# A change to a kernel

A Trainium2 kernel in Tile. Each change is traced through the code before it is run; then its result is given, and at the end why.

## The inputs

From the reference program:

~~~python
D_MODEL = 1024
BATCH = 1
SEQ = 512
DEPTH = 2
DEC_BATCH = 8
DEC_SEQ = 4
PAST_LEN = 1024
PAGE_SIZE = 128
WINDOW = 128
SWA_BLOCK = WINDOW
HD_A = 64
HQ_A = 8
HKV_A = 2
G_A = HQ_A // HKV_A
H_B = 4
DK_B = 64
DV_B = 128
GATE_RANK = 16
GATE_TAU = 16.0
GLA_CHUNK = 64
CONV_W = 3
D_FF = ((8 * D_MODEL // 3 + 127) // 128) * 128
N_EVEN = (DEPTH + 1) // 2
N_ODD = DEPTH // 2
EPS = 1e-6
SPLIT_EVEN = (HQ_A * HD_A, HKV_A * HD_A, HKV_A * HD_A, H_B * DK_B, H_B * DK_B, H_B * DV_B, H_B * DV_B, GATE_RANK)
D_IN_EVEN = sum(SPLIT_EVEN)
D_MIX_EVEN = HQ_A * HD_A + H_B * DV_B
kernel_name = "hybrid_swa_gla_shortconv_convffn_step"
_drawn_inputs = setup_inputs
def setup_inputs(seed: int = 0) -> dict:
    key = jax.random.key(seed)
    ks = jax.random.split(key, 24)
    f32 = jnp.float32
    D = D_MODEL
    F2 = 2 * D_FF
    def nrm(k, shape, scale):
        return jax.random.normal(k, shape, f32) * scale
    return {
        "x_prompt": nrm(ks[0], (BATCH, SEQ, D), 1.0),
        "x_sample": nrm(ks[1], (DEC_BATCH, DEC_SEQ, D), 1.0),
        "cache_swa_k": nrm(ks[2], (N_EVEN, DEC_BATCH, WINDOW, HKV_A, HD_A), 1.0),
        "cache_swa_v": nrm(ks[3], (N_EVEN, DEC_BATCH, WINDOW, HKV_A, HD_A), 1.0),
        "state_gla": nrm(ks[4], (N_EVEN, DEC_BATCH, H_B, DK_B, DV_B), 0.5),
        "state_conv": nrm(ks[5], (N_ODD, DEC_BATCH, CONV_W - 1, D), 1.0),
        "state_ffn": nrm(ks[6], (DEPTH, DEC_BATCH, CONV_W - 1, F2), 1.0),
        "norm_mix_pre": 1.0 + nrm(ks[7], (DEPTH, D), 0.05),
        "norm_mix_post": 1.0 + nrm(ks[8], (DEPTH, D), 0.05),
        "norm_ffn_pre": 1.0 + nrm(ks[9], (DEPTH, D), 0.05),
        "norm_ffn_post": 1.0 + nrm(ks[10], (DEPTH, D), 0.05),
        "w_in_even": nrm(ks[11], (N_EVEN, D, D_IN_EVEN), D ** -0.5),
        "w_gate_up": nrm(ks[12], (N_EVEN, GATE_RANK, H_B * DK_B), GATE_RANK ** -0.5),
        "b_gate": nrm(ks[13], (N_EVEN, H_B * DK_B), 0.1),
        "attn_sinks": nrm(ks[14], (N_EVEN, HQ_A), 0.5),
        "gla_norm": 1.0 + nrm(ks[15], (N_EVEN, H_B * DV_B), 0.05),
        "w_out_even": nrm(ks[16], (N_EVEN, D_MIX_EVEN, D), D_MIX_EVEN ** -0.5),
        "w_in_odd": nrm(ks[17], (N_ODD, D, 3 * D), D ** -0.5),
        "conv_w_odd": nrm(ks[18], (N_ODD, CONV_W, D), CONV_W ** -0.5),
        "w_out_odd": nrm(ks[19], (N_ODD, D, D), D ** -0.5),
        "ffn_up": nrm(ks[20], (DEPTH, D, F2), D ** -0.5),
        "ffn_conv_w": nrm(ks[21], (DEPTH, CONV_W, F2), CONV_W ** -0.5),
        "ffn_conv_b": nrm(ks[22], (DEPTH, F2), 0.02),
        "ffn_down": nrm(ks[23], (DEPTH, D_FF, D), D_FF ** -0.5),
    }
def setup_inputs(seed=0):
    import zlib
    import numpy as np
    out = dict(_drawn_inputs(seed))
    spreads = {}
    factors = {}
    for name, (base, spread) in spreads.items():
        noise = np.random.default_rng([zlib.crc32(name.encode()), seed]).standard_normal(out[name].shape)
        drawn = base * np.exp(spread * noise) if base else spread * noise
        out[name] = __import__('jax').numpy.asarray(drawn.astype(out[name].dtype))
    for name, factor in factors.items():
        out[name] = (out[name] * factor).astype(out[name].dtype)
    return out
~~~

## The kernel

This version passes the check below. Parts that the changes do not touch are left out, as marked.

~~~python
from contextlib import ExitStack
import numpy as np
import concourse.bacc as _bacc
import concourse.bass as bass
import concourse.tile as tile
from concourse import mybir
from concourse._compat import with_exitstack
from concourse.bass_utils import run_bass_kernel_spmd as _run
from concourse.masks import make_identity
F32 = mybir.dt.float32
F32R = mybir.dt.float32r
U32 = mybir.dt.uint32
# ... lines 13 to 15 left out
P = 128
D = 1024
NC = D // P
TP = 512
NB, NT = 8, 4
TS = NB * NT
T = TP + TS
HALF = ((0, 256), (256, 288))
W = 128
HD = 64
# ... lines 26 to 32 stand in the diff
AW = 568
SLOPES = [2.0 ** (-(i + 1)) for i in range(8)]
QA, KA, VA, QB, KB, VB, RB, GLR = 0, 512, 640, 768, 1024, 1280, 1792, 2304
def _constants():
# ... lines 37 to 40 left out
    ndist = np.where(ok, -dist, 2.0 * NEG).astype(np.float32)
    rows = np.arange(P)
    n4, h, t = rows // 32, (rows // 4) % 8, rows % 4
    sl = np.array(SLOPES)[h]
    dbias = np.full((P, 2, P + TS), NEG, np.float32)
# ... lines 46 to 52 left out
    hsel = (h[:, None] == np.arange(8)[None, :]).astype(np.float32)
# ... lines 54 to 69 left out
CA_N = 256 + 2 * (P + TS) + 16
CB_N = 10 * P + 32 * 2 + 8
# ... lines 72 to 111 left out
    conv_s,
    ffn_s,
):
# ... lines 115 to 124 stand in the diff
    uid = [0]
    def nm(s):
        uid[0] += 1
        return f"{s}{uid[0]}"
    def at(dt=F32, w=T, s="a"):
        return apool.tile([P, w], dt, tag="a", name=nm(s))
# ... lines 131 to 137 stand in the diff
        return hpool.tile([P, 288], F32, tag="h", name=nm("h"))
    def vt_(n, s="v"):
        return vpool.tile([P, n], F32, tag="v", name=nm(s))
    def bc_mid(ap2, n):
        return ap2.unsqueeze(1).to_broadcast([ap2.shape[0], n, ap2.shape[1]])
    ident = cpool.tile([P, P], F32, tag="ident", name="ident")
    make_identity(nc, ident)
    ones = cpool.tile([P, 1], F32, tag="ones", name="ones")
    V.memset(ones, 1.0)
    warm = cpool.tile([P, 1], F32, tag="warm", name="warm")
    S.activation(warm, ones, AF.Square)
    mhalf = cpool.tile([P, 8], F32, tag="mhalf", name="mhalf")
    V.memset(mhalf, -0.5)
# ... lines 151 to 200 stand in the diff
            ins.ins,
            first.ins.name,
            mybir.DependencyInfo(mybir.DependencyClass.NoSync, mybir.DependencyReason.DATA),
            reason="issue order",
        )
# ... lines 206 to 235 stand in the diff
        return [[(j, 0), (j, 1)] for j in range(j0, j0 + n)]
    def load_rows(parts):
        n = sum(r for _, r in parts)
        rows = tt(w=P, s="rows")
        k = 0
        for src, r in parts:
            nc.scalar.dma_start(rows[k : k + r, :], src)
            k += r
        return rows, n
    def to_cols(dst, rows, n):
        ps = pst()
        transpose(ps[:, :n], rows[:n, :])
        S.activation(dst, ps[:, :n], AF.Copy)
    def rstd_half(ss, bc, hf, lag=None):
        ps = pst()
        t0, n = HALF[hf]
        starts = (0, 128) if hf == 0 else (256, 384, T - P)
        k = len(starts)
        for i, s0 in enumerate(starts):
            ins = PE.matmul(ps[:, i : i + 1], lhsT=ss[:, s0 : s0 + P], rhs=ones, start=True, stop=True)
# ... lines 256 to 259 left out
        root = G.tensor_tensor(r[:, :k], r[:, :k], mhalf[:, :k], ALU.pow)
        pb = ps[:, 16 : 16 + n]
        for i, s0 in enumerate(starts):
            lhs = r[:, i : i + 1].to_broadcast([P, P])
            if i == 2:
                ins = PE.matmul(pb[:, 256:288], lhsT=lhs, rhs=ident[:, 96:128], start=True, stop=True)
            else:
                ins = PE.matmul(pb[:, i * P : (i + 1) * P], lhsT=lhs, rhs=ident, start=True, stop=True)
        if lag:
            fence(ins, lag[1])
        S.activation(bc[:, t0 : t0 + n], pb, AF.Copy)
# ... lines 271 to 335 stand in the diff
    def new_x():
        return [at(F32R, s="xh") for _ in range(NC)], [at(F32R, s="xl") for _ in range(NC)]
    def split(h, lo, src, sl, g=None):
        if g is None:
            S.activation(h, src, AF.Copy)
            V.tensor_tensor(lo, src, h.bitcast(F32), ALU.subtract)
        else:
            S.activation(h, src, AF.Copy, scale=g)
            V.scalar_tensor_tensor(lo, src, g, h.bitcast(F32), ALU.mult, ALU.subtract)
    def accum_sq(ss, src, c, sl, after=None):
        if c == 0:
            S.activation(ss[:, sl], src, AF.Square)
        else:
            q = ht()
            n = sl.stop - sl.start
            S.activation(q[:, :n], src, AF.Square)
            ins = (V if c == NC - 1 else G).tensor_tensor(ss[:, sl], ss[:, sl], q[:, :n], ALU.add)
            if after is not None and c < NC - 1:
                behind(ins, after)
    xh, xl = new_x()
    bc = at(s="bc")
    def x_chunk(c):
        xt = xts[c // 2]
        for hf in range(2):
            t0, n = HALF[hf]
# ... lines 361 to 367 stand in the diff
            split(xh[c][:, sl], xl[c][:, sl], ps[:, :n], sl, gcol(0, 0, c))
            V.tensor_copy(xres[c][:, sl], ps[:, :n])
    LAG_X = ((0.5, 2.0), (1.5, 3.0))
    xss = at(s="ss")
    def x_hook(kb):
        if kb == 0:
            x_chunk(0)
        for hf in range(2):
            t0, n = HALF[hf]
            accum_sq(xss, xres[kb][:, t0 : t0 + n], kb, slice(t0, t0 + n))
        if kb + 1 < NC:
            x_chunk(kb + 1)
# ... lines 380 to 393 left out
    class Post:
# ... lines 395 to 400 left out
        def ev(self, m, first=True, last=True):
            def f(hf, ps):
                t0, n = HALF[hf]
                sl = slice(t0, t0 + n)
                if first:
                    S.activation(self.m[m][:, sl], ps[:, :n], AF.Copy)
                else:
                    V.tensor_tensor(self.m[m][:, sl], self.m[m][:, sl], ps[:, :n], ALU.add)
                if last:
                    src = ps[:, :n] if first else self.m[m][:, sl]
                    self.square(self.cnt[hf], src, hf, sl)
                    self.collect(m, hf, sl)
                    self.cnt[hf] += 1
                    if self.cnt[hf] == NC:
                        self.finish(hf)
            return f
        def square(self, m, src, hf, sl):
            accum_sq(self.ss, src, m, sl)
        def collect(self, m, hf, sl):
            pass
        def finish(self, hf):
            root = rstd_half(self.ss, self.bc, hf, (3.0, 4.4) if hf == 0 else (5.0, 7.0))
            if hf == 0:
# ... lines 424 to 430 stand in the diff
                lo()
            self.next_norm(0, root)
            vhold[:] = [self.apply(1)]
            self.next_norm(1)
        def apply(self, hf):
            t0, n = HALF[hf]
            sl = slice(t0, t0 + n)
            self.later = []
            order = []
            def chain(ins):
                if order:
# ... lines 442 to 446 left out
            def add(c):
                x = xres[c][:, sl]
                chain(V.tensor_tensor(x, x, self.m[c][:, sl], ALU.add))
                if self.nk is not None:
                    S.activation(self.xh[c][:, sl], x, AF.Copy, scale=gcol(self.nk, self.nl, c))
            def low(c):
# ... lines 453 to 455 left out
                h, lo = self.xh[c][:, sl].bitcast(F32), self.xl[c][:, sl]
# ... lines 457 to 469 left out
        def next_norm(self, hf, after=None):
# ... lines 471 to 478 left out
    class Final(Post):
# ... lines 480 to 542 left out
        def finish(self, hf):
# ... lines 544 to 548 left out
            ps = pg.tile([P, 512], F32, tag="pg", name=nm("pt"))
# ... lines 550 to 554 left out
            step = V.tensor_scalar(r[:, :3], ps[:, :3], 1.0 / D, EPS, ALU.mult, ALU.add)
# ... lines 556 to 563 left out
            for g in range(2):
                for i, t0 in enumerate(self.BLOCKS):
                    y = self.x[i][g]
                    V.scalar_tensor_tensor(y, self.mt[i][g], r[:, i : i + 1], y, ALU.mult, ALU.add)
# ... lines 568 to 570 left out
            V.scalar_tensor_tensor(self.xs, ms[:, :256], r[:, 2:3], self.xs, ALU.mult, ALU.add)
            nc.scalar.dma_start(y_sample.rearrange("n t (q d) -> q (n t) d", q=4), self.xs)
    ALL8 = [[(j, 0)] for j in range(8)] + [[(j, 1)] for j in range(8)]
    LAST8 = seq(4) + [[(j, 0)] for j in range(4, 8)] + [[(j, 1)] for j in range(4, 8)]
    def even_mixer(xh, xl, bc, post):
# ... lines 576 to 597 stand in the diff
            V.tensor_tensor(tmp8, sink, hsel, ALU.mult)
            V.tensor_reduce(srow[:, 0:1], tmp8, AX.X, ALU.add)
            V.tensor_scalar(srow[:, 1:2], srow[:, 0:1], -1.0, None, ALU.mult)
            G.memset(wg[:64, :], 0.0)
# ... lines 602 to 608 stand in the diff
        def ev_to(get, scale=None, rows=P):
            def f(hf, ps):
                sl, n = sl_(hf)
                dst = get()
                if scale is None:
                    V.tensor_tensor(dst[:rows, sl], ps[:rows, :n], bc[:rows, sl], ALU.mult)
                else:
                    V.scalar_tensor_tensor(dst[:rows, sl], ps[:rows, :n], scale, bc[:rows, sl], ALU.mult, ALU.mult)
            return f
        raw = []
        def ev_raw(get, rows=P):
# ... lines 620 to 625 left out
        def ev_list(lst, i, scale=None):
# ... lines 627 to 652 left out
        st = {}
# ... lines 654 to 880 left out
        def head_out(o, m, t0):
# ... lines 882 to 885 left out
            if t0 == TP:
                p6 = pt.rearrange("p (a b i s t) -> p a b i s t", a=2, b=2, i=4, t=NT)
                for h in range(4):
# ... lines 889 to 897 left out
                    split(hh[:, d], hl[:, d], o2[:, s], None)
                return
            for h in range(4):
                hh, hl = ohl(4 + h)
                s = slice(h * m, h * m + m)
                d = slice(t0, t0 + m)
                V.tensor_tensor(o2[:, s], pt[:, s], sr[h][:, d], ALU.mult)
# ... lines 905 to 911 stand in the diff
            ps = pst()
            for hb in range(2):
                if j > 0:
                    PE.matmul(
                        ps[:, hb * 256 : hb * 256 + 256],
                        lhsT=st["qe%d" % hb][:, j * P : j * P + P],
# ... lines 918 to 921 left out
                for par in range(2):
                    h = 2 * hb + par
                    c0 = ((j % 2) * 2 + hb) * P
# ... lines 925 to 932 left out
            pS = pg.tile([P, 512], F32, tag="pg", name=nm("pS"))
            for hb in range(2):
                for par in range(2):
                    h = 2 * hb + par
                    c0 = (j % 2) * 256 + h * 64
# ... lines 938 to 958 left out
        def gla_sample():
            S0 = []
            for hb in range(2):
                for kk in range(2):
                    s0 = at(w=512, s="S0").rearrange("p (n e) -> p n e", n=4)
                    src = state_gla[0, 4 * kk : 4 * kk + 4, 2 * hb : 2 * hb + 2]
                    nc.sync.dma_start(s0, src.rearrange("n h d e -> (h d) n e"))
                    S0.append(s0)
            st["S0"] = S0
            vt, As, kd = st["vt"][4], st["As"], st["kd"][2]
# ... lines 969 to 975 stand in the diff
                G.memset(z[:TS, :], 0.0)
                zv = z[:TS, :].rearrange("p (r n s t) -> p r n s t", r=2, n=NB, t=NT)
                for par in range(2):
                    r = slice(64 * par, 64 * par + 64)
                    G.tensor_copy(
                        qv[r, :, par, :], st["qe%d" % hb][r, TP:T].rearrange("p (n t) -> p n t", t=NT)
                    )
                    c0 = par * 64 + hb * TS
                    G.tensor_copy(zv[:, par, :, par, :], As[:TS, c0 : c0 + TS].rearrange("p (n t) -> p n t", t=NT))
                qz.append(q)
                az.append(z)
            yield
            for a in range(2):
                for hb in range(2):
                    c0 = (2 * a + hb) * P
# ... lines 991 to 1156 left out
        def decode():
            KT = [tt(w=512, s="KT") for _ in range(2)]
            kc, vc = [], []
            for lst, src in ((kc, cache_k), (vc, cache_v)):
                for k in range(2):
                    c = at(w=512, s="kv").rearrange("p (n f) -> p n f", n=4)
                    nc.sync.dma_start(c, src[0, 4 * k : 4 * k + 4].rearrange("n w h d -> w n (h d)"))
                    lst.append(c)
            for k in range(2):
                ps = pst()
# ... lines 1167 to 1173 stand in the diff
                for kv in range(2):
                    r = slice(64 * kv, 64 * kv + 64)
                    G.tensor_copy(qz5[r, :, kv, c, :], qa[c][r, TP:T].rearrange("p (n t) -> p n t", t=4))
            yield
            ps = pst()
            K = P + TS
            for n in range(NB):
                r = slice(32 * (n % 4), 32 * (n % 4) + 32)
                c0 = (n // 4) * K
                ql = qz[:, n * 32 : n * 32 + 32]
# ... lines 1184 to 1188 left out
            s3 = s.rearrange("p (g s) -> p g s", g=2)
# ... lines 1190 to 1231 left out
        kb[0] = at(s="ev")
        jobs = [(8, xh, xl, ev_raw(lambda: kb[0])), (8, xh, xl, ev_raw(lambda: glrT, rows=64), True)]
# ... lines 1234 to 1241 left out
        def tick():
            for g in list(threads):
                if next(g, 1) is not None:
                    threads.remove(g)
        pace = [1.0, 0.0]
        def paced():
            pace[1] += pace[0]
            while pace[1] >= 1.0 - 1e-6:
                pace[1] -= 1.0
                tick()
        def step(n, rate=1.0, hook=None):
            js = jobs[pos[0] : pos[0] + n]
# ... lines 1254 to 1262 stand in the diff
        def gla():
            st["on"] = []
            yield from vtoks()
# ... lines 1266 to 1280 left out
        step(2, hook=x_hook)
        for hf in range(2):
# ... lines 1283 to 1312 left out
        def second():
            paced()
            groups[0] += 1
            if groups[0] >= 2:
                head(5)
            if groups[0] == 8:
                while g in threads:
                    if next(g, 1) is not None:
                        threads.remove(g)
                head(5)
                pace[0] = 0.75
            if groups[0] == 4:
                threads.append(decode())
# ... lines 1326 to 1332 left out
        def third():
# ... lines 1334 to 1339 left out
        run([(4, oh[:4], ol[:4], post.ev(m, False, True)) for m in range(8)], ALL8, tick=third)
    early = {}
    def ffn_rows(l):
        cw = cpool.tile([P, 2, 2 * C2], F32, tag="cw", name=nm("cw"))
        wr = ffn_conv_w[l].rearrange("i (c p) -> (i c) p", p=P)
        br = ffn_conv_b[l : l + 1].rearrange("e (c p) -> (e c) p", p=P)
# ... lines 1346 to 1362 stand in the diff
    def odd_rows():
        stT = cpool.tile([P, NB * 2 * 8], F32, tag="scT", name="scT")
        to_cols(stT, *load_rows([(state_conv[0].rearrange("n i (c p) -> (n i c) p", p=P), P)]))
        early["odd"] = stT
    def ffn(l, xh, xl, bc, post):
        cw, stT = early["ffn", l]
        def cv(i, c):
            return cw[:, i // 2, (i % 2) * C2 + c : (i % 2) * C2 + c + 1]
        stv = stT.rearrange("p (n i c) -> p n i c", n=NB, i=2)
        uc = kpool.tile([P, 18 * C2], F32, tag="k", name=nm("uc"))
        ucv = uc.rearrange("p (g i c) -> p g i c", g=9, i=2)
        us = {}
        gs = {}
        def smp(t):
# ... lines 1377 to 1421 stand in the diff
            c0 += n
            if last:
                out_states(uc, ffn_p[l, 0].rearrange("i (c p) -> (i c) p", p=P),
                           ffn_s[l].rearrange("n i (c p) -> (n i c) p", p=P), 2 * C2)
                if isinstance(post, Final):
# ... lines 1427 to 1433 stand in the diff
        for g in range(0, len(spans), 4):
            ps = pst()
            o = tt(w=512, s="so")
            for i, (r0, r1) in enumerate(spans[g : g + 4]):
                transpose(ps[: r1 - r0, i * P : i * P + P], uc[:, r0:r1])
            for i, (r0, r1) in enumerate(spans[g : g + 4]):
                c = slice(i * P, i * P + P)
                S.activation(o[: r1 - r0, c], ps[: r1 - r0, c], AF.Copy)
                if r0 == 0:
# ... lines 1443 to 1445 left out
    FIRST4 = [[(j, 0) for j in range(5)], [(j, 1) for j in range(3)]]
    FIRST4 += [[(j, 1)] for j in range(3, 5)]
    SPARE = [(j, 1) for j in range(1, 3)]
    def odd_mixer(xh, xl, bc, post):
        stT = early["odd"]
        stv = stT.rearrange("p (n i c) -> p n i c", n=NB, i=2)
        uc = cpool.tile([P, 18 * 8], F32, tag="ucc", name="ucc")
        ucv = uc.rearrange("p (g i c) -> p g i c", g=9, i=2)
# ... lines 1454 to 1459 left out
        def smp(t):
            return t[:, TP + 2 : TP + 2 + 6 * NB].rearrange("p (n k) -> p n k", k=6)
        def tv(t, t0=TP):
            return t[:, t0 : t0 + TS].rearrange("p (n t) -> p n t", t=NT)
# ... lines 1464 to 1466 left out
        def ev(kind, c):
            def f(hf, ps):
                t0, n = HALF[hf]
                sl = slice(t0, t0 + n)
                if kind == 0:
                    if hf == 0:
                        tmp["s", c] = tt(s="s1")
                        u = tt(w=AW, s="cu")
                        G.memset(u[:, 0:2], 0.0)
                        G.tensor_copy(smp(u)[:, :, 0:2], stv[:, :, :, c])
                        tmp["u", c] = u
                    V.tensor_tensor(tmp["s", c][:, sl], ps[:, :n], bc2[:, sl], ALU.mult)
                    return
                u = tmp["u", c]
                if kind == 1:
                    s1 = tmp["s", c]
                    if hf == 0:
                        tmp["y", c] = tt(w=AW, s="y")
                        V.tensor_tensor(u[:, 2:258], ps[:, 0:256], s1[:, 0:256], ALU.mult)
                    else:
                        V.tensor_tensor(u[:, 258:514], ps[:, 0:256], s1[:, 256:512], ALU.mult)
                        V.tensor_tensor(smp(u)[:, :, 2:6], tv(ps, 256), tv(s1), ALU.mult)
                        G.tensor_copy(
                            ucv[:, :, :, c], u[:, TP : TP + 54].rearrange("p (g k) -> p g k", k=6)[:, :, 0:2]
                        )
                    y = tmp["y", c]
                    a, e = (0, 256) if hf == 0 else (256, 560)
                    S.activation(y[:, a:e], u[:, a + 2 : e + 2], AF.Copy, scale=wc(2, c))
                    for i in (1, 0):
                        V.scalar_tensor_tensor(y[:, a:e], u[:, a + i : e + i], wc(i, c), y[:, a:e], ALU.mult, ALU.add)
                    V.tensor_tensor(y[:, a : a + 256], y[:, a : a + 256], bc[:, a : a + 256], ALU.mult)
                    if hf == 1:
                        V.tensor_tensor(smp(y)[:, :, 0:4], smp(y)[:, :, 0:4], tv(bc), ALU.mult)
                    return
                y = tmp["y", c]
                if hf == 0:
                    zh[c], zl[c] = at(F32R, s="zh"), at(F32R, s="zl")
                    tmp["z", c] = tt(s="z")
                z = tmp["z", c]
                V.tensor_tensor(z[:, t0 : t0 + 256], ps[:, 0:256], y[:, t0 : t0 + 256], ALU.mult)
                if hf == 1:
                    V.tensor_tensor(tv(z), tv(ps, 256), smp(y)[:, :, 0:4], ALU.mult)
                split(zh[c][:, sl], zl[c][:, sl], z[:, sl], None)
            return f
        jobs = []
# ... lines 1512 to 1517 left out
        run([(8, zh, zl, post.ev(m)) for m in range(8)], LAST8)
    p1 = Post(1, 0, 2, 0)
# ... lines 1520 to 1552 left out
_OUTS = {
    "y_prompt": (1, TP, D),
    "y_sample": (NB, NT, D),
# ... lines 1556 to 1559 left out
    "ffn_p": (2, 1, 2, 2 * F),
    "swa_k_s": (1, NB, W, 2, HD),
    "swa_v_s": (1, NB, W, 2, HD),
    "gla_s": (1, NB, 4, 64, P),
    "conv_s": (1, NB, 2, D),
# ... lines 1565 to 1571 stand in the diff
    for name, shape in _OUTS.items():
        aps.append(nc.dram_tensor(name, shape, F32, kind="ExternalOutput").ap())
    with tile.TileContext(nc, schedule_with_timeline_sim=True) as tc:
        tile_hybrid_step(tc, *aps)
    return nc
def kernel(**inputs):
    arrays = {n: np.ascontiguousarray(np.asarray(inputs[n])) for n in _INS}
    arrays["const_a"], arrays["const_b"] = _constants()
# ... lines 1580 to 1582 left out
~~~

## The check

Each version is built for the chip and then run in the instruction-level simulator with its race detector on. The run must end, and the outputs must be finite and agree with the reference within bounds. A version can fail by a data race, a semaphore race, a deadlock, NaN or inf, wrong values, a read of memory that it has not written, or a refusal by the build. The simulator fills memory that was never written with NaN and refuses most reads of bytes that still belong to an earlier tile. Tile gives a tile its slot at its first write; tiles of one tag take their slots in the order in which the code first writes them, while other ready work may be reordered; a deadlock over slots is found when the kernel is built.

## Change 1, to the kernel above

~~~diff
--- before.py
+++ after.py
@@ -26,7 +26,9 @@
 F = 2816
 FC = F // P
 C2 = 2 * FC
-PARTS = (5, 5, 4, 4, 4)
+PARTS = (4, 4, 4, 4, 4, 2)
+UN = 4 * P
+MID = T // 2
 GLV = (64, 32, 16, 8, 4, 2, 1)
 EPS = 1e-6
 NEG = -1e30
@@ -115,10 +117,10 @@
     nc = tc.nc
     V, S, G, PE = nc.vector, nc.scalar, nc.gpsimd, nc.tensor
     cpool = ctx.enter_context(tc.tile_pool(name="cpool", bufs=1))
-    apool = ctx.enter_context(tc.tile_pool(name="apool", bufs=40))
-    wpool = ctx.enter_context(tc.tile_pool(name="wpool", bufs=5))
+    apool = ctx.enter_context(tc.tile_pool(name="apool", bufs=47))
+    wpool = ctx.enter_context(tc.tile_pool(name="wpool", bufs=10))
     kpool = ctx.enter_context(tc.tile_pool(name="kpool", bufs=2))
-    hpool = ctx.enter_context(tc.tile_pool(name="hpool", bufs=3))
+    hpool = ctx.enter_context(tc.tile_pool(name="hpool", bufs=6))
     vpool = ctx.enter_context(tc.tile_pool(name="vpool", bufs=8))
     pg = ctx.enter_context(tc.tile_pool(name="pg", bufs=5, space=bass.MemoryType.PSUM))
     px = ctx.enter_context(tc.tile_pool(name="px", bufs=3, space=bass.MemoryType.PSUM))
@@ -131,7 +133,7 @@
     def tt(w=T, s="t"):
         return apool.tile([P, w], F32, tag="t", name=nm(s), bufs=10)
     def sm_(w=256, s="m"):
-        return apool.tile([P, w], F32, tag="m", name=nm(s), bufs=3)
+        return hpool.tile([P, w], F32, tag="h", name=nm(s))
     def pst(s="ps"):
         return px.tile([P, 512], F32, tag="px", name=nm(s))
     def ht():
@@ -151,50 +153,85 @@
     def transpose(out, in_):
         k = in_.shape[0]
         PE.transpose(out, in_, ident[:k, :k])
-    loaders = []
+    units = []
     wready = []
     hold = []
     vhold = []
+    def raw_tile():
+        return wpool.tile([P, UN], F32, tag="wr", name=nm("wr"), bufs=8)
     def prepare(upto, eng=V):
-        while len(wready) <= min(upto, len(loaders) - 1):
-            n, load = loaders[len(wready)]
-            wr = wpool.tile([P, 8 * P], F32, tag="wr", name=nm("wr"), bufs=2)
-            wl = wpool.tile([P, 8 * P], F32R, tag="wl", name=nm("wl"))
-            wh = wpool.tile([P, 8 * P], F32R, tag="wh", name=nm("wh"))
-            load(wr)
-            ins = S.activation(wh[:, :n], wr[:, :n], AF.Copy)
+        while len(wready) <= min(upto, len(units) - 1):
+            load = units[len(wready)]
+            src = load()
+            wl = wpool.tile([P, UN], F32R, tag="wl", name=nm("wl"))
+            wh = wpool.tile([P, UN], F32R, tag="wh", name=nm("wh"))
+            ins = S.activation(wh, src, AF.Copy)
+            in_turn("hi", ins)
             if hold:
                 behind(ins, hold[0])
-            ins = eng.tensor_tensor(wl[:, :n], wr[:, :n], wh[:, :n].bitcast(F32), ALU.subtract)
+            ins = eng.tensor_tensor(wl, src, wh.bitcast(F32), ALU.subtract)
+            in_turn("lo" if eng is V else "lo_g", ins)
             if vhold and eng is V:
                 behind(ins, vhold[0])
-            if load is load_glr:
-                wk, lk = (t.rearrange("p (k c) -> p k c", k=8) for t in (wh, wl))
+            if load in packed_units:
+                wk, lk = (t.rearrange("p (k c) -> p k c", k=4) for t in (wh, wl))
                 eng.tensor_copy(wk[:, :, 16:32], lk[:, :, 0:16])
             wready.append((wh, wl))
-    def cols(w, c0, r0=0, nkb=8):
-        n = 2 * P if nkb == 4 else P
-        def load(wr):
-            nc.sync.dma_start(
-                wr[:, : nkb * n].rearrange("p (k c) -> p k c", k=nkb),
-                w[r0 : r0 + nkb * P, c0 : c0 + n].rearrange("(k p) c -> p k c", p=P),
+    packed_units = []
+    turn = {}
+    def in_turn(what, ins):
+        if what in turn:
+            behind(ins, turn[what])
+        turn[what] = ins
+    def unit(w, r0, c0, nkb=4):
+        def load():
+            wr = raw_tile()
+            ins = nc.sync.dma_start(
+                wr.rearrange("p (k c) -> p k c", k=nkb),
+                w[r0 : r0 + nkb * P, c0 : c0 + UN // nkb].rearrange("(k p) c -> p k c", p=P),
             )
-        return (nkb * n, load)
+            in_turn("load", ins)
+            return wr
+        return load
+    def cols(w, c0):
+        return [unit(w, r0, c0) for r0 in (0, 4 * P)]
     def down(w, r0, nkb):
-        step = 2 if nkb == 4 else 1
-        return [cols(w, m * P, r0, nkb) for m in range(0, NC, step)]
+        if nkb == 8:
+            return [u for m in range(NC) for u in cols(w, m * P)]
+        step = 4 // nkb
+        return [unit(w, r0, m * P, nkb) for m in range(0, NC, step)]
+    def quads(w, c1, c2):
+        t = {}
+        def add(k, x, y, op):
+            t[k] = wpool.tile([P, UN], F32, tag="ws", name=nm("ws"), bufs=3)
+            in_turn("sum", G.tensor_tensor(t[k], t[x], t[y], op))
+        def first():
+            for k, r0, c0 in (("11", 0, c1), ("21", 0, c2), ("22", 4 * P, c2), ("12", 4 * P, c1)):
+                t[k] = unit(w, r0, c0)()
+            return t["11"]
+        def second():
+            add("s1", "21", "22", ALU.add)
+            add("s2", "s1", "11", ALU.subtract)
+            return t["s2"]
+        def fifth():
+            add("s3", "11", "21", ALU.subtract)
+            return t["s3"]
+        def sixth():
+            add("s4", "12", "s2", ALU.subtract)
+            return t["s4"]
+        return [first, second, lambda: t["s1"], lambda: t["12"], fifth, sixth, lambda: t["22"]]
     nxt = [0]
     def mm3(ps, w, i, xh, xl, kb, n, sl, first, last, packed=False):
         wh, wl = w
         wh, wl = wh[:, i * P : i * P + P], wl[:, i * P : i * P + P]
-        ins = PE.matmul(ps[:, :n], lhsT=wh, rhs=xh[kb][:, sl], start=first, stop=False)
+        ins = PE.matmul(ps[:, :n], lhsT=wh, rhs=xh[kb][:, sl], start=first, stop=False, skip_group_check=True)
         for f in fences:
             f[0] -= 3 * n / 2400.0
             if f[0] < 0.0:
                 behind(ins, f[1])
-        PE.matmul(ps[:, :n], lhsT=wh, rhs=xl[kb][:, sl], start=False, stop=last and packed)
+        PE.matmul(ps[:, :n], lhsT=wh, rhs=xl[kb][:, sl], start=False, stop=last and packed, skip_group_check=True)
         if not packed:
-            PE.matmul(ps[:, :n], lhsT=wl, rhs=xh[kb][:, sl], start=False, stop=last)
+            PE.matmul(ps[:, :n], lhsT=wl, rhs=xh[kb][:, sl], start=False, stop=last, skip_group_check=True)
     fences = []
     def behind(ins, first):
         tc.add_manual_dep(
@@ -206,30 +243,42 @@
     def fence(ins, us):
         fences.append([us, ins])
     late = []
-    def run(jobs, order, ahead=2, hook=None, tick=None, spare=()):
+    def run(jobs, order, ahead=4, hook=None, tick=None, spare=()):
         base = nxt[0]
-        per = 2 if jobs[0][0] == 4 else 1
-        nxt[0] += len(jobs) // per
+        nkb = jobs[0][0]
+        per = 2 if nkb == 2 else 1
+        nu = max(1, nkb // 4)
+        nxt[0] += nu * len(jobs) // per
+        def at_unit(j, kb):
+            if per == 2:
+                return base + j // 2, kb * 2 + j % 2
+            return base + j * nu + kb // 4, kb % 4
         for grp in order:
-            prepare(base + max(j for j, _ in grp) // per + ahead)
+            prepare(at_unit(max(j for j, _ in grp), nkb - 1)[0] + ahead)
             pss = []
             for j, hf in grp:
                 pss.append(pst() if (j, hf) in spare else pg.tile([P, 512], F32, tag="pg", name=nm("pg")))
-            nkb = jobs[grp[0][0]][0]
             for kb in range(nkb):
                 if hook:
                     hook(kb)
                 for (j, hf), ps in zip(grp, pss):
                     _, xh, xl, ev, *packed = jobs[j]
                     t0, n = HALF[hf]
-                    i = kb * per + j % per
-                    mm3(ps, wready[base + j // per], i, xh, xl, kb, n, slice(t0, t0 + n), kb == 0, kb == nkb - 1, *packed)
+                    u, i = at_unit(j, kb)
+                    mm3(ps, wready[u], i, xh, xl, kb, n, slice(t0, t0 + n), kb == 0, kb == nkb - 1, *packed)
             while late and grp[0][1] == 1:
                 late.pop(0)()
             for (j, hf), ps in zip(grp, pss):
                 jobs[j][3](hf, ps)
             if tick:
                 tick()
+    def product(ps, xs, first, ahead=8):
+        u = nxt[0]
+        nxt[0] += 1
+        prepare(u + ahead)
+        xh, xl = zip(*xs)
+        for kb in range(4):
+            mm3(ps, wready[u], kb, xh, xl, kb, MID, slice(0, MID), first and kb == 0, kb == 3)
     def halves(n):
         return [[(j, hf)] for j in range(n) for hf in range(2)]
     def seq(n, j0=0):
@@ -271,65 +320,83 @@
         return root
     xres = [cpool.tile([P, T], F32, tag=f"x{c}", name=f"xres{c}") for c in range(NC)]
     wi = w_in_even[0]
-    def load_qa(c):
-        def load(wr):
-            wr = wr.rearrange("p (k c) -> p k c", k=8)
+    def load_qa(c, r0):
+        def load():
+            wr = raw_tile()
+            wv = wr.rearrange("p (k c) -> p k c", k=4)
             for kv in range(2):
                 o = QA + 256 * kv + 64 * c
                 nc.sync.dma_start(
-                    wr[:, :, kv * 64 : kv * 64 + 64], wi[:, o : o + 64].rearrange("(k p) c -> p k c", p=P)
+                    wv[:, :, kv * 64 : kv * 64 + 64],
+                    wi[r0 : r0 + 4 * P, o : o + 64].rearrange("(k p) c -> p k c", p=P),
                 )
-        return (8 * P, load)
-    def load_glr(wr):
-        G.memset(wr, 0.0)
-        wr = wr.rearrange("p (k c) -> p k c", k=8)
-        nc.sync.dma_start(wr[:, :, :16], wi[:, GLR : GLR + 16].rearrange("(k p) c -> p k c", p=P))
+            return wr
+        return load
+    def load_glr(r0):
+        def load():
+            wr = raw_tile()
+            G.memset(wr, 0.0)
+            nc.sync.dma_start(
+                wr.rearrange("p (k c) -> p k c", k=4)[:, :, :16],
+                wi[r0 : r0 + 4 * P, GLR : GLR + 16].rearrange("(k p) c -> p k c", p=P),
+            )
+            return wr
+        packed_units.append(load)
+        return load
     def load_out_even(m):
-        def load(wr):
-            wr = wr.rearrange("p (k c) -> p k c", k=4)
+        def load():
+            wr = raw_tile()
             for kv in range(2):
                 nc.sync.dma_start(
-                    wr[kv * 64 : kv * 64 + 64, :, :],
-                    w_out_even[0][256 * kv : 256 * kv + 256, m * P : m * P + 2 * P].rearrange("(c p) m -> p c m", p=64),
+                    wr.rearrange("p (k c) -> p k c", k=4)[kv * 64 : kv * 64 + 64, :, :],
+                    w_out_even[0][256 * kv : 256 * kv + 256, m * P : m * P + P].rearrange("(c p) m -> p c m", p=64),
                 )
-        return (8 * P, load)
-    loaders.append(cols(wi, KB))
-    loaders.append((8 * P, load_glr))
+            return wr
+        return load
+    units += cols(wi, KB)
+    units += [load_glr(0), load_glr(4 * P)]
     for o in (KB + P, QB, QB + P, VB, VB + P, VB + 2 * P, VB + 3 * P, VA, KA):
-        loaders.append(cols(wi, o))
-    loaders.extend(load_qa(c) for c in range(4))
-    loaders.extend(cols(wi, RB + P * c) for c in range(4))
-    loaders.extend(down(w_out_even[0], 512, 4))
-    loaders.extend(load_out_even(m) for m in range(0, 8, 2))
-    def ffn_loaders(l):
+        units += cols(wi, o)
+    for c in range(4):
+        units += [load_qa(c, 0), load_qa(c, 4 * P)]
+    for c in range(4):
+        units += cols(wi, RB + P * c)
+    units += down(w_out_even[0], 512, 4)
+    units += [load_out_even(m) for m in range(8)]
+    def ffn_units(l):
         c0 = 0
-        for n in PARTS:
+        for pi, n in enumerate(PARTS):
             for c in range(c0, c0 + n):
-                loaders.append(cols(ffn_up[l], c * P))
-                loaders.append(cols(ffn_up[l], F + c * P))
-            loaders.extend(down(ffn_down[l], c0 * P, n))
+                if pi == 0:
+                    units.extend(cols(ffn_up[l], c * P) + cols(ffn_up[l], F + c * P))
+                else:
+                    units.extend(quads(ffn_up[l], c * P, F + c * P))
+            units.extend(down(ffn_down[l], c0 * P, n))
             c0 += n
-    ffn_loaders(0)
+    ffn_units(0)
     for c in range(8):
         for o in (D, 2 * D, 0):
-            loaders.append(cols(w_in_odd[0], o + c * P))
-    loaders.extend(down(w_out_odd[0], 0, 8))
-    ffn_loaders(1)
+            units += cols(w_in_odd[0], o + c * P)
+    units += down(w_out_odd[0], 0, 8)
+    ffn_units(1)
     gv = cpool.tile([P, 92], F32, tag="gv", name="gv")
     xts = []
     def load_x(g):
-        xt = wpool.tile([P, 4, 256], F32, tag="wh" if g < 2 else "wl", name=nm("xt"))
-        nc.sync.dma_start(xt, x_prompt[0].rearrange("(j p) d -> p j d", p=P)[:, :, g * 256 : g * 256 + 256])
+        xt = []
+        for hf in range(2):
+            xt.append(wpool.tile([P, 2, 256], F32, tag="wh" if hf == 0 else "wl", name=nm("xt")))
+            src = x_prompt[0].rearrange("(j p) d -> p j d", p=P)
+            nc.sync.dma_start(xt[hf], src[:, 2 * hf : 2 * hf + 2, g * 256 : g * 256 + 256])
         xts.append(xt)
     load_x(0)
     r0 = load_rows([(norm_mix_pre.rearrange("l (c p) -> (l c) p", p=P), 16)])
     xs_tok = kpool.tile([P, 1024], F32, tag="k", name="xs_tok")
     nc.scalar.dma_start(xs_tok[:TS, :], x_sample.rearrange("n t d -> (n t) d"))
     to_cols(gv[:, 0:16], *r0)
-    prepare(0)
+    prepare(1)
     for g in range(1, 4):
         load_x(g)
-    prepare(1)
+    prepare(3)
     def gcol(kind, l, c):
         k = kind * 16 + l * 8 + c
         return gv[:, k : k + 1]
@@ -361,7 +428,7 @@
             ps = pst()
             o = (c % 2) * P
             for k in range(2):
-                transpose(ps[:, k * P : k * P + P], xt[:, 2 * hf + k, o : o + P])
+                transpose(ps[:, k * P : k * P + P], xt[hf][:, k, o : o + P])
             if hf == 1:
                 transpose(ps[:, 256:288], xs_tok[:TS, c * P : c * P + P])
             sl = slice(t0, t0 + n)
@@ -424,7 +491,7 @@
                 self.xh, self.xl = new_x()
                 self.nss = at(s="nss")
                 self.nbc = at(s="nbc")
-                prepare(nxt[0] + 3, G)
+                prepare(nxt[0] + 7, G)
                 self.apply(0)
                 return
             for lo in self.later:
@@ -576,22 +643,23 @@
         glrT, qb, kb, vb = at(s="glrT"), [None] * 2, [None] * 2, [None] * 4
         ka, va, qa = at(s="ka"), at(s="va"), [None] * 4
         sr = [None] * 4
-        ca = cpool.tile([P, CA_N], F32, tag="ca", name="ca")
-        cb = cpool.tile([P, CB_N], F32, tag="cb", name="cb")
-        ndist = ca[:, :256]
-        dbias = ca[:, 256 : 256 + 2 * (P + TS)].rearrange("p (g s) -> p g s", g=2)
-        hsel = ca[:, CA_N - 16 : CA_N - 8]
-        nslope = ca[:, CA_N - 8 : CA_N]
-        U, L = cb[:, 0:P], cb[:, P : 2 * P]
-        mk = [cb[:, (2 + i) * P : (3 + i) * P] for i in range(8)]
-        o = 10 * P
-        Us, Ls, nsel = cb[:TS, o : o + 32], cb[:TS, o + 32 : o + 64], cb[:TS, o + 64 : o + 72]
+        ca0, ca1 = at(w=272, s="ca"), at(w=320, s="ca")
+        cb0, cb1, cb2 = at(w=328, s="cb"), at(w=512, s="cb"), at(w=512, s="cb")
+        ndist = ca0[:, :256]
+        hsel, nslope = ca0[:, 256:264], ca0[:, 264:272]
+        dbias = ca1.rearrange("p (g s) -> p g s", g=2)
+        U, L = cb0[:, 0:P], cb0[:, P : 2 * P]
+        mk = [(cb1, cb2)[i // 4][:, i % 4 * P : i % 4 * P + P] for i in range(8)]
+        o = 2 * P
+        Us, Ls, nsel = cb0[:TS, o : o + 32], cb0[:TS, o + 32 : o + 64], cb0[:TS, o + 64 : o + 72]
         sink = cpool.tile([P, 8], F32, tag="sink", name="sink")
         nsink = cpool.tile([P, 8], F32, tag="nsink", name="nsink")
         srow = cpool.tile([P, 2], F32, tag="srow", name="srow")
-        wg = cpool.tile([P, 256], F32, tag="wg", name="wg")
+        wg = at(w=256, s="wg")
         def even_consts():
-            nc.sync.dma_start(ca, const_a)
+            nc.sync.dma_start(ca0[:, :256], const_a[:, :256])
+            nc.sync.dma_start(ca0[:, 256:], const_a[:, CA_N - 16 :])
+            nc.sync.dma_start(ca1, const_a[:, 256 : CA_N - 16])
             nc.sync.dma_start(sink, attn_sinks[0:1, :].to_broadcast([P, 8]))
             V.tensor_scalar(nsink, sink, -1.0, None, ALU.mult)
             tmp8 = vt_(8)
@@ -602,7 +670,10 @@
             for r in (0, 16):
                 nc.sync.dma_start(wg[r : r + 16, :], w_gate_up[0])
             nc.sync.dma_start(wg[32:33, :], b_gate)
-            nc.sync.dma_start(cb, const_b)
+            nc.sync.dma_start(cb0[:, : 2 * P], const_b[:, : 2 * P])
+            nc.sync.dma_start(cb0[:, 2 * P :], const_b[:, 10 * P :])
+            nc.sync.dma_start(cb1, const_b[:, 2 * P : 6 * P])
+            nc.sync.dma_start(cb2, const_b[:, 6 * P : 10 * P])
         def sl_(hf):
             t0, n = HALF[hf]
             return slice(t0, t0 + n), n
@@ -905,7 +976,7 @@
                 split(hh[:, d], hl[:, d], o2[:, s], None)
         def gla_chunk(j):
             if j == 0:
-                st["S"] = cpool.tile([P, 512], F32, tag="S", name="S")
+                st["S"] = at(w=512, s="S")
                 G.memset(st["S"], 0.0)
             Sb = st["S"].rearrange("p (b r e) -> p b r e", b=2, r=2)
             vt, A, kd = st["vt"][j], st["A"], st["kd"][j // 2]
@@ -969,7 +1040,7 @@
             po = pst()
             qz, az = [], []
             for hb in range(2):
-                q = cpool.tile([P, NB * 32], F32, tag=f"qz{hb}", name=nm("qz"))
+                q = at(w=NB * 32, s="qz")
                 G.memset(q, 0.0)
                 qv = q.rearrange("p (n s t) -> p n s t", n=NB, t=NT)
                 z = at(w=512, s="az")
@@ -1167,7 +1238,7 @@
                 for i in range(4):
                     transpose(ps[:, i * P : i * P + P], kc[k][:, i, :])
                 S.activation(KT[k], ps, AF.Copy)
-            qz = cpool.tile([P, 256], F32, tag="qz", name=nm("qz"))
+            qz = at(w=256, s="qz")
             G.memset(qz, 0.0)
             qz5 = qz.rearrange("p (n k c t) -> p n k c t", n=NB, k=2, c=4)
             for c in range(4):
@@ -1254,9 +1325,9 @@
             pos[0] += n
             pace[0] = rate
             if hook:
-                run(js, [[(j, hf) for j in range(n) for hf in range(2)]], 2, hook)
+                run(js, [[(j, hf) for j in range(n) for hf in range(2)]], 4, hook)
             else:
-                run(js, halves(n), 3, tick=paced)
+                run(js, halves(n), 6, tick=paced)
         def drain():
             while threads:
                 tick()
@@ -1346,17 +1417,18 @@
         for i, parts in enumerate(([(wr[0 : 2 * C2], 2 * C2)], [(wr[2 * C2 :], C2), (br, C2)])):
             to_cols(cw[:, i, :], *load_rows(parts))
         NR = NB * 2 * C2
-        rows = wpool.tile([P, 6, P], F32, tag="wr", name=nm("srow"), bufs=2)
+        rows = [raw_tile().rearrange("p (j f) -> p j f", j=4) for _ in range(2)]
         src = state_ffn[l].rearrange("n i (c p) -> (n i c) p", p=P)
-        nc.scalar.dma_start(rows[:, 0:5, :], src[0 : 5 * P].rearrange("(j p) f -> p j f", p=P))
-        nc.scalar.dma_start(rows[: NR - 5 * P, 5, :], src[5 * P :])
+        nc.scalar.dma_start(rows[0], src[0 : 4 * P].rearrange("(j p) f -> p j f", p=P))
+        nc.scalar.dma_start(rows[1][:, 0, :], src[4 * P : 5 * P])
+        nc.scalar.dma_start(rows[1][: NR - 5 * P, 1, :], src[5 * P :])
         stT = kpool.tile([P, NR], F32, tag="k", name=nm("stT"))
         for g in range(2):
             ps = pst()
             n = 0
             for k in range(4 * g, min(6, 4 * g + 4)):
                 m = min(P, NR - k * P)
-                transpose(ps[:, n : n + m], rows[:m, k, :])
+                transpose(ps[:, n : n + m], rows[g][:m, k % 4, :])
                 n += m
             S.activation(stT[:, g * 512 : g * 512 + n], ps[:, :n], AF.Copy)
         early["ffn", l] = (cw, stT)
@@ -1377,45 +1449,107 @@
             return t[:, TP + 2 : TP + 2 + 6 * NB].rearrange("p (n k) -> p n k", k=6)
         def tv(t, t0=TP):
             return t[:, t0 : t0 + TS].rearrange("p (n t) -> p n t", t=NT)
+        def open_u(c):
+            u = us[c] = tt(w=AW, s="u")
+            G.memset(u[:, 0:2], 0.0)
+            G.tensor_copy(smp(u)[:, :, 0:2], stv[:, :, :, c])
+            return u
         def ev(c):
             def f(hf, ps):
-                if c not in us:
-                    u = tt(w=AW, s="u")
-                    G.memset(u[:, 0:2], 0.0)
-                    G.tensor_copy(smp(u)[:, :, 0:2], stv[:, :, :, c])
-                    us[c] = u
-                u = us[c]
+                u = us[c] if c in us else open_u(c)
                 if hf == 0:
                     V.tensor_tensor(u[:, 2:258], ps[:, 0:256], bc[:, 0:256], ALU.mult)
                     return
                 V.tensor_tensor(u[:, 258:514], ps[:, 0:256], bc[:, 256:512], ALU.mult)
                 V.tensor_tensor(smp(u)[:, :, 2:6], tv(ps, 256), tv(bc), ALU.mult)
-                G.tensor_copy(ucv[:, :, :, c], u[:, TP : TP + 54].rearrange("p (g k) -> p g k", k=6)[:, :, 0:2])
-                y = tt(w=AW, s="y")
-                S.activation(y[:, 0:560], u[:, 2:562], AF.Identity, scale=cv(2, c), bias=cv(3, c))
-                V.scalar_tensor_tensor(y[:, 0:560], u[:, 1:561], cv(1, c), y[:, 0:560], ALU.mult, ALU.add)
-                V.scalar_tensor_tensor(y[:, 0:560], u[:, 0:560], cv(0, c), y[:, 0:560], ALU.mult, ALU.add)
-                if c < FC:
-                    S.activation(y[:, 0:560], y[:, 0:560], AF.Gelu_apprx_tanh)
-                us[c] = y
-                if c >= FC:
-                    ya, yb = us.pop(c - FC), us.pop(c)
-                    g, gl = at(F32R, s="gh"), at(F32R, s="gl")
-                    V.tensor_tensor(ya[:, 0:TP], ya[:, 0:TP], yb[:, 0:TP], ALU.mult)
-                    V.tensor_tensor(smp(ya)[:, :, 0:4], smp(ya)[:, :, 0:4], smp(yb)[:, :, 0:4], ALU.mult)
-                    split(g[:, 0:TP], gl[:, 0:TP], ya[:, 0:TP], None)
-                    split(tv(g), tv(gl), smp(ya)[:, :, 0:4], None)
-                    gs[c - FC] = (g, gl)
+                conv(c)
             return f
+        def conv(c):
+            u = us[c]
+            G.tensor_copy(ucv[:, :, :, c], u[:, TP : TP + 54].rearrange("p (g k) -> p g k", k=6)[:, :, 0:2])
+            y = tt(w=AW, s="y")
+            S.activation(y[:, 0:560], u[:, 2:562], AF.Identity, scale=cv(2, c), bias=cv(3, c))
+            V.scalar_tensor_tensor(y[:, 0:560], u[:, 1:561], cv(1, c), y[:, 0:560], ALU.mult, ALU.add)
+            V.scalar_tensor_tensor(y[:, 0:560], u[:, 0:560], cv(0, c), y[:, 0:560], ALU.mult, ALU.add)
+            if c < FC:
+                S.activation(y[:, 0:560], y[:, 0:560], AF.Gelu_apprx_tanh)
+            us[c] = y
+            if c >= FC:
+                ya, yb = us.pop(c - FC), us.pop(c)
+                g, gl = at(F32R, s="gh"), at(F32R, s="gl")
+                V.tensor_tensor(ya[:, 0:TP], ya[:, 0:TP], yb[:, 0:TP], ALU.mult)
+                V.tensor_tensor(smp(ya)[:, :, 0:4], smp(ya)[:, :, 0:4], smp(yb)[:, :, 0:4], ALU.mult)
+                split(g[:, 0:TP], gl[:, 0:TP], ya[:, 0:TP], None)
+                split(tv(g), tv(gl), smp(ya)[:, :, 0:4], None)
+                gs[c - FC] = (g, gl)
+        xq = {k: [None] * 4 for k in ("11", "21", "22", "t1", "t2", "t3", "t4")}
+        lo_h, hi_h = slice(0, MID), slice(MID, T)
+        def normed(c, sl):
+            x = tt(s="xn")
+            V.scalar_tensor_tensor(x[:, sl], xres[c][:, sl], gcol(2, l, c), bc[:, sl], ALU.mult, ALU.mult)
+            return x
+        def keep(src, k, *names):
+            h, lo = at(F32R, s="qh"), at(F32R, s="ql")
+            n = MID * len(names)
+            split(h[:, :n], lo[:, :n], src[:, :n], None)
+            for i, name in enumerate(names):
+                s = slice(i * MID, i * MID + MID)
+                xq[name][k] = (h[:, s], lo[:, s])
+        def sums(k):
+            xa, xb = normed(k, slice(0, T)), normed(k + 4, slice(0, T))
+            u, v = tt(s="xu"), tt(s="xv")
+            G.tensor_tensor(u[:, lo_h], xa[:, hi_h], xa[:, lo_h], ALU.subtract)
+            G.tensor_tensor(u[:, hi_h], xb[:, hi_h], u[:, lo_h], ALU.subtract)
+            keep(u, k, "t1", "t2")
+            G.tensor_tensor(v[:, lo_h], xb[:, hi_h], xa[:, hi_h], ALU.subtract)
+            G.tensor_tensor(v[:, hi_h], xb[:, lo_h], u[:, hi_h], ALU.subtract)
+            keep(v, k, "t3", "t4")
+        def plain(k):
+            keep(normed(k + 4, slice(0, T)), k, "21", "22")
+            keep(normed(k, lo_h), k, "11")
+        def bank():
+            return pg.tile([P, 512], F32, tag="pg", name=nm("pg"))
+        def pair(c):
+            h = slice(0, MID)
+            pa, pb, pc, pd = bank(), bank(), bank(), bank()
+            p1, p5, u2, u3 = ht(), ht(), ht(), ht()
+            ua, ub = open_u(c), open_u(FC + c)
+            product(pa, xq["11"], True)
+            S.activation(p1[:, h], pa[:, h], AF.Copy)
+            product(pb, xq["t2"], True)
+            V.tensor_tensor(u2[:, h], pb[:, h], p1[:, h], ALU.add)
+            product(pc, xq["t1"], True)
+            S.activation(p5[:, h], pc[:, h], AF.Copy)
+            product(pa, xq["21"], False)
+            S.activation(ua[:, 2 : 2 + MID], pa[:, h], AF.Copy)
+            product(pb, xq["t3"], False)
+            V.tensor_tensor(u3[:, h], pb[:, h], p1[:, h], ALU.add)
+            product(pc, xq["22"], False)
+            n = TP - MID
+            V.tensor_tensor(ua[:, 2 + MID : 2 + TP], pc[:, :n], u2[:, :n], ALU.add)
+            V.tensor_tensor(smp(ua)[:, :, 2:6], tv(pc, n), tv(u2, n), ALU.add)
+            conv(c)
+            product(pd, xq["t4"], True)
+            G.tensor_tensor(ub[:, 2 + MID : 2 + TP], u3[:, :n], p5[:, :n], ALU.add)
+            G.tensor_tensor(smp(ub)[:, :, 2:6], tv(u3, n), tv(p5, n), ALU.add)
+            V.tensor_tensor(ub[:, 2 : 2 + MID], pd[:, h], u3[:, h], ALU.add)
+            conv(FC + c)
         c0 = 0
         for pi, n in enumerate(PARTS):
-            jobs = []
-            for c in range(c0, c0 + n):
-                jobs += [(8, xh, xl, ev(c)), (8, xh, xl, ev(FC + c))]
             if pi == 0:
-                run(jobs, FIRST4 + seq(len(jobs) - 5, 5), spare=SPARE)
+                jobs = []
+                for c in range(c0, c0 + n):
+                    jobs += [(8, xh, xl, ev(c)), (8, xh, xl, ev(FC + c))]
+                todo = [None] + list(range(4))
+                def tick():
+                    if len(todo) > 0:
+                        k = todo.pop(0)
+                        if k is not None:
+                            sums(k)
+                run(jobs, FIRST4 + seq(len(jobs) - 5, 5), spare=SPARE, tick=tick)
             else:
-                run(jobs, seq(len(jobs)))
+                for c in range(c0, c0 + n):
+                    pair(c)
             last = pi == len(PARTS) - 1
             gh = [gs[c][0] for c in range(c0, c0 + n)]
             gl = [gs[c][1] for c in range(c0, c0 + n)]
@@ -1427,7 +1561,11 @@
                     post.begin()
                 else:
                     odd_rows()
-            run([(n, gh, gl, post.ev(m, pi == 0, last)) for m in range(8)], ALL8 if last else seq(8))
+            rest = list(range(4)) if pi == 0 else []
+            def tick2():
+                if rest:
+                    plain(rest.pop(0))
+            run([(n, gh, gl, post.ev(m, pi == 0, last)) for m in range(8)], ALL8 if last else seq(8), tick=tick2)
     def out_states(uc, dst_p, dst_s, n0):
         total = 9 * n0
         spans = [(0, n0)] + [(r, min(r + P, total)) for r in range(n0, total, P)]
@@ -1565,7 +1703,7 @@
     "ffn_s": (2, NB, 2, 2 * F),
 }
 def _build(arrays):
-    nc = _bacc.Bacc("TRN2", target_bir_lowering=False, num_devices=1)
+    nc = _bacc.Bacc("TRN2", target_bir_lowering=False, num_devices=1, dynamic_dma_scratch_size=4096)
     aps = []
     for name, a in arrays.items():
         aps.append(nc.dram_tensor(name, a.shape, mybir.dt.from_np(a.dtype), kind="ExternalInput").ap())
~~~

### Trace

1. Hunks in order.
   - `PARTS` becomes (4,4,4,4,4,2); `UN`=512, `MID`=272.
   - Tag "a" goes from 40 to 47 slots, wpool to 10, hpool to 6. `sm_` moves to tag "h".
   - Weights become half-size units. "wr" has 8 slots of 2048 bytes, "ws" has 3. `quads` builds seven units per FFN channel pair.
   - `mm3` gets `skip_group_check`. `run` indexes through `at_unit`. `product` runs four k-blocks.
   - Loaders, `load_x`, the constants, `S`, `qz` and `wg` are re-homed, mostly into "a".
   - The FFN state rows use two raw tiles.
   - FFN parts 1 to 5 use `pair` on operands kept by `sums` and `plain`.
   - DMA scratch falls to 4096 bytes.

2. Unit indexing. For nkb=8, nu=2, so job j, kb=5 maps to unit base+2j+1, block 1, which matches `cols` (r0 = 0, then 512). For nkb=4, unit base+j, block kb. For nkb=2, `down` has step 2 and `unit(w, r0, m*P, 2)` is 256 columns wide; `base + j // 2, kb * 2 + j % 2` picks block kb and column half j%2. This agrees with the layout.

3. Is the algebra of `pair` right? With A11, A12 the c1 weights (upper and lower rows), A21, A22 the c2 weights, and B split at token 272:
   - s1=A21+A22, s2=s1−A11, s3=A11−A21, s4=A12−s2.
   - t1=B12−B11, t2=B22−t1, t3=B22−B12, t4=B21−t2.
   - Unit order 11, s2, s1, 12, s3, s4, 22 meets operands 11, t2, t1, 21, t3, 22, t4 in `pair`.
   - pa = A11B11+A12B21 = C11. pc + u2 = s1t1+s4B22+s2t2+A11B11 = C12. u3+p5 = C22. pd+u3 = C21, because t4 carries the minus sign.
   The result is exact up to rounding.

4. Does the second product into a bank accumulate? `product(pa, xq["21"], False)` issues `start=False`, and nothing restarts pa in between. The Trainium skill's PSUM page says a synchronised read in the middle of a group is allowed, and that a matmul without `first_mm` adds where the bit is set. The bits for columns 0 to 271 are set by the first product. Slices: TP−MID=240, `tv(pc, 240)` covers 240:272, and ua gets 2:274 and 274:514. All are in range.

5. Does `sums` read `bc` before its second half exists? A deferred norm may sit in `late` (the lines are left out). `late` is emptied in the first group with hf 1, before that group's `tick`. The first tick pops `None`, so `sums(0)` follows that group in program order. Seven groups give seven ticks, enough for `None` and four sums.

6. Weight slots. `product` prepares to u+8, so nine "wh"/"wl" pairs are open against 10 slots. Raw tiles: two quads hold 8 of 8. Their first writes run in order and the older quad's readers do not need the newer one. For "ws", s3 and s4 follow s1 and s2; s4 itself reads s2, but it can take the slot of s1, whose readers come earlier. No cycle appears here.

7. Tags "t" and "h" in part 0 and `pair`. After the second group, u for jobs 3 and 4 and y for c=1 remain. `sums` adds four: 7 of 10. `pair` opens p1, p5, u2, u3: 4 of 6 in "h". Both fit.

8. Tag "a" has 47 slots. How many of its tiles must be alive together?
   - `keep` opens `at(F32R, s="qh"), at(F32R, s="ql")`: two tiles.
   - `sums(k)` calls it twice and `plain(k)` twice, so 8 tiles per k, and 32 for four k.
   - Every `pair` reads all of these through `xq`, up to the last pair of part 5, so none is released in parts 1 to 4.
   - `gs[c - FC] = (g, gl)`: two per channel, and `gh`/`gl` of the whole part are read by the down `run` after the pairs. A part of 4 holds 8.

9. The accumulators `self.m`: eight of them, written at part 0 by `S.activation(self.m[m][:, sl], ...)` and added to in every later part. Their allocation is in left-out lines, so can they lie outside "a"? Each spans columns 0 to 543 of fp32, so 2176 bytes, and eight take 17408.
   - In the earlier code the visible sizes are: "a" 87040, "t" 22720, "m" 3072, wpool 49152, kpool 8192, "h" 3456, xres 17408, ca 2368, cb 5408, S 2048, the three qz 3072, wg 1024. That is 204960.
   - ident, gv, cw, scT and ucc add 2672: 207632.
   - The limit there, with 16 KiB of scratch, is about 212,800, leaving about 5,200. A separate home of 17408 could not fit, and tag "t" with 10 slots could not lend eight through the u and y tiles. So `self.m` must take "a" slots.

10. Run part 1 with that. After part 0's down, xh, xl, the part-0 `gh`/`gl` and, after `plain(3)`, `bc` are free.
    - Held: 32 + 8 = 40.
    - Pairs 4, 5 and 6 add 2 each: 46.
    - Pair 7: `g, gl = at(F32R, s="gh"), at(F32R, s="gl")`; g's first write takes slot 47 and gl needs a 48th.
    - Release of any `gh`/`gl` needs the down matmuls, which need gl of pair 7. Release of any q tile needs pairs of parts 2 to 5. Release of `m` needs the last part.
    - The part-2 pairs do not help: their own g tiles come behind gl in the tag's order, and the q tiles stay until the last pair.
    The wait closes on itself in every schedule.

11. Correction check on part 0's down: 32 + 8 + bc + m0 to m5 = 47, so m6 waits. There the matmuls of m6 and m7 need only four of five "pg" banks, and finishing them frees the gh tiles. That place resolves; part 1 does not, since no reader of gl can run without gl.

12. Space after the change: "a" 102272, "t" 22720, wr 16384, wl and wh 40960, ws 6144, kpool 8192, "h" 6912 at 288 columns, xres 17408: 220992, plus about 2860 of small constants, 223852 against about 225,100. The vpool widths and any wider `sm_` are left out, so the total cannot be closed; a refusal for space is possible but not shown.

13. Weighing: algebra, indexing and PSUM accumulation hold. The slot demand of 48 against 47 in the fourth pair of part 1 follows from printed lifetimes, with the home of `self.m` inferred from bytes. The forecast is a slot deadlock found when the kernel is built, with a space refusal as the lesser possibility.

Verdict before the run: it deadlocks (chance of passing: 17 in 100).

### Result

The version deadlocked.

~~~text
DeadlockException: Deadlock detected!
Tile ws1063_5660 (needed by I-5661, InstTensorTensor from kernel.py::207) is waiting for a slot of tag 'ws' of pool 'wpool' (bufs=3); all of that tag's slots are held by ws1036_5540, ws1037_5542, ws1060_5654.
Tile wr1093_5803 (needed by I-5804, InstDMACopy from kernel.py::189) is waiting for a slot of tag 'wr' of pool 'wpool' (bufs=8); all of that tag's slots are held by wr1030_5504, wr1031_5506, wr1068_5670, wr1069_5672, wr1070_5674, wr1071_5676, wr1091_5799, wr1092_5801.
Tile wh1043_5577 (needed by I-5578, InstActivation from kernel.py::168) is waiting for a slot of tag 'wh' of pool 'wpool' (bufs=10); all of that tag's slots are held by wh1000_5255, wh1003_5274, wh1006_5293, wh1009_5312, wh1012_5331, wh1016_5357, wh1033_5509, wh1039_5545, wh981_5188, wh997_5236.
Tile pg1025_5445 (needed by I-5449, InstMatmult from kernel.py::227) is waiting for a slot of tag 'pg' of pool 'pg' (bufs=5); all of that tag's slots are held by pg1020_5388, pg1021_5389, pg1022_5416, pg1023_5417, pg1024_5444.
Tile gl1019_5381 (needed by I-5385, InstTensorTensor from kernel.py::408) is waiting for a slot of tag 'a' of pool 'apool' (bufs=47); all of that tag's slots are held by gh1018_5380, gh914_4875, gh950_5046, gh983_5211, gl915_4876, gl951_5047, gl984_5212, m679_3670, m680_3671, m681_3672, m682_3673, m683_3674, m684_3675, m685_3676, m686_3677, qh732_3987, qh734_3993, qh744_4045, qh746_4051, qh754_4096, qh756_4102, qh774_4195, qh776_4201, qh806_4396, qh809_4402, qh817_4442, qh820_4448, qh828_4488, qh831_4494, qh839_4534, qh842_4540, ql733_3988, ql735_3994, ql745_4046, ql747_4052, ql755_4097, ql757 [cut]
If the tiles on a line above must be live at the same time, raise bufs= for their tag or give some of them another tag.
  line 1718, in kernel: nc = _build(arrays)
  line 1712, in _build: with tile.TileContext(nc, schedule_with_timeline_sim=True) as tc:
~~~

## Trying a fix

Steps 8 to 10 found this fault: gl1019 is the 48th tile of tag 'a' against bufs=47, with m679 to m686 held. All listed 'a' holders match, though the line is cut. Parts of two after part 0 need no extra bytes and lower the peak to 44.

~~~diff
--- before.py
+++ after.py
@@ -27,5 +27,5 @@
 FC = F // P
 C2 = 2 * FC
-PARTS = (4, 4, 4, 4, 4, 2)
+PARTS = (4, 2, 2, 2, 2, 2, 2, 2, 2, 2)
 UN = 4 * P
 MID = T // 2
~~~

Kept operands take 32 slots, accumulators 8 and one part of two channels 4: 44 of 47, and the down run then frees the gh and gl tiles. The widths still sum to 22, and `down`, `run` and `at_unit` already handle two blocks. SBUF use does not grow. Risks are the space total left open by step 12, a wait in the second layer or final norm that the deadlock hid, and rounding; none is shown. Chance of passing: 60 in 100.

The patched version passed the check.

The run confirms that smaller parts remove the slot deadlock and the check found no second fault behind it; the patched version was not run on a chip. The patch cures the fault but gives up parts of four after part 0: ten down runs per layer replace six. "lower the peak to 44" is false: 44 is what parts 1 to 9 must hold at once, and part 0's down still fills 47. Packing two `"11"` halves per tile in `plain` would save 4 slots instead; that was not run.

## Why change 1 failed

A slot frees only after its tile's last reader; the rule comes from the code and the message. A part's `gh`/`gl` tiles wait for its down `run`, so they all add to whatever outlives the part. Before the change the FFN kept no operand copies for later parts: the 16 tiles of `xh` and `xl` served every up projection. With `bc`, eight accumulators and the ten `gh`/`gl` tiles of a part of five, that made 35 of 40 slots.

On a chip. The build stops while the instructions are being ordered, so no program exists and nothing reaches a chip.

The trace in hindsight. Step 10 decided it: "g's first write takes slot 47 and gl needs a 48th".

Step 11 is false in "32 + 8 + bc + m0 to m5 = 47, so m6 waits". `plain(3)` runs after m3's group and last reads `bc` before its final q tiles are written, so `bc` is free by then. The count with m6 is 32 + 8 + 7 = 47, and m7 takes a slot that a `gh` or `gl` tile frees.

Step 9 inferred the home of `self.m` from bytes, since its lines are left out; the message confirms tag 'a'. The space refusal left open in step 12 did not appear: the patched version changes no pool's `bufs` or tile width, and it passed.

To carry over. When a change keeps operand tiles alive across several parts of a loop, add them to the accumulators and to the tiles one part collects before its consumer runs, and compare that sum with the tag's `bufs`.
